# A change to a kernel

A Trainium2 kernel in raw Bass. Each change is traced through the code before it is run; then its result is given, and at the end why.

## The inputs

From the reference program:

~~~python
D_MODEL = 1024
BATCH = 1
SEQ = 512
DEPTH = 1
CTX_LEN = 256
GRID_W = 64
GDN_HEADS = 4
GDN_HEAD_DIM = 128
GDN_WIDTH = GDN_HEADS * GDN_HEAD_DIM
CONV_W = 5
CHUNK = 64
ROPE_BASE = 10000.0
NA_HEADS = 8
NA_HEAD_DIM = 64
NA_WIDTH = NA_HEADS * NA_HEAD_DIM
NA_ROWS = 8
NA_COLS = 16
MIX_WIDTH = GDN_WIDTH + NA_WIDTH
IN_COLS = 4 * GDN_WIDTH + 4 * GDN_HEADS + 3 * NA_WIDTH
N_EXPERTS = 16
CAPACITY_FACTOR = 2
D_EXPERT = 1024
EPS = 1e-6
DEPTH_2 = 2
N_META = 16
D_MIX = D_MODEL
D_POOL = D_MIX // 4
D_CONV = D_MIX // 4
D_RET = D_MIX - D_POOL - D_CONV
POOL_WINDOWS = (2, 4, 8, 16)
N_POOL_GROUPS = len(POOL_WINDOWS)
POOL_GROUP = D_POOL // N_POOL_GROUPS
CONV_WIDTH = 31
RET_HEADS = 4
RET_HEAD_DIM = D_RET // RET_HEADS
D_FF = ((8 * D_MODEL // 3 + 63) // 64) * 64
D_IN = D_POOL + 2 * D_CONV + 4 * D_RET
DEEPNORM_ALPHA = (2.0 * DEPTH_2) ** 0.25
DEEPNORM_BETA = (8.0 * DEPTH_2) ** -0.25
LN_EPS = 1e-5
_drawn_inputs = setup_inputs
def setup_inputs(seed=0):
    out = dict(first_inputs(seed))
    for name, value in second_inputs(seed + 1).items():
        if name != "x":
            out[name + "_2"] = value
    return out
def setup_inputs(seed=0):
    import zlib
    import numpy as np
    out = dict(_drawn_inputs(seed))
    spreads = {}
    factors = {'b_mod': 3.33,
     'norm_ffn': 2.715,
     'a_log': 3.447,
     'gdn_norm': 3.768,
     'na_rpb': 8.0,
     'pool_scale_2': 5.206,
     'conv_db_2': 8.0,
     'conv_ln_g_2': 6.159,
     'conv_ln_b_2': 8.0,
     'ret_gn_g_2': 5.336}
    for name, (base, spread) in spreads.items():
        noise = np.random.default_rng([zlib.crc32(name.encode()), seed]).standard_normal(out[name].shape)
        drawn = base * np.exp(spread * noise) if base else spread * noise
        out[name] = __import__('jax').numpy.asarray(drawn.astype(out[name].dtype))
    for name, factor in factors.items():
        out[name] = (out[name] * factor).astype(out[name].dtype)
    return out
~~~

## The kernel

This version passes the check below. Parts that the changes do not touch are left out, as marked.

~~~python
import numpy as np
import concourse.bass as bass
from concourse import mybir
from contextlib import ExitStack
F32 = mybir.dt.float32
F32R = mybir.dt.float32r
U32 = mybir.dt.uint32
ALU = mybir.AluOpType
ACT = mybir.ActivationFunctionType
AX = mybir.AxisListType
P = 128
D = 1024
DK = D // P
T, TC = 512, 256
TT, TCT, NT = T // P, TC // P, (T + TC) // P
HG, DH = 4, 128
HN, DN = 8, 64
GRID = 64
# ... lines 19 to 27 left out
SLOT = 4096
RING = 6
RING1 = 3
NE, CAP = 16, 64
NL, NMETA = 2, 16
L = T + NMETA
LH = L // 2
DFF = 2752
FT = -(-DFF // P)
W13C = FT // 2
GROUPS = [(0, 6), (6, 8), (14, FT - 14)]
# ... lines 39 to 43 left out
RH, RD = 4, 128
LN_EPS = 1e-5
# ... lines 46 to 74 left out
    row = np.floor(tok / GRID)[:, :, None] * inv
# ... lines 76 to 96 left out
    scale = float(RD) ** -0.5
# ... lines 98 to 103 left out
        for half in range(2):
# ... lines 105 to 109 left out
        for half in range(2):
# ... lines 111 to 114 left out
    out, at = {}, 0
# ... lines 116 to 119 left out
class Map:
    def __init__(self, arena, start, end, base=0):
        self.arena, self.at, self.end, self.base = arena, start, end, base
    def take(self, *shape):
        n = int(np.prod(shape))
        assert self.at + n <= self.end, (self.at, n, self.end)
        v = self.arena[:, self.at - self.base:self.at - self.base + n]
        self.at += n
        if len(shape) == 2:
            v = v.rearrange("p (a b) -> p a b", a=shape[0])
        elif len(shape) == 3:
            v = v.rearrange("p (a b c) -> p a b c", a=shape[0], b=shape[1])
        return v
# ... lines 133 to 140 left out
        at = sorted(s.num for s in self.held)
# ... lines 142 to 156 left out
        def sem(name):
            return ctx.enter_context(nc.semaphore(name))
        TOTAL = 53100
        arena_at = -(-nc.sbuf_base // 32) * 32
        arena = nc.alloc_sbuf_tensor_at("arena", [P, TOTAL], F32, offset=arena_at)
        PS = ctx.enter_context(nc.psum_tensor("PS", [P, 8, 512], F32))
# ... lines 163 to 165 left out
        E = dict(nc=nc, A=A, out=out, sem=sem, arena=arena, PS=PS, slots=slots, arrived=arrived,
                 used=used, TOTAL=TOTAL, arena_at=arena_at,
                 low=nc.alloc_sbuf_tensor_at("low", [P, RING * SLOT], F32, offset=arena_at))
        HIGH = RING * SLOT
        E["high"] = nc.alloc_sbuf_tensor_at("high", [P, TOTAL - HIGH], F32, offset=arena_at + 4 * HIGH)
# ... lines 171 to 177 left out
def first_block(E):
    nc, A, arena, PS, slots = (E[k] for k in ("nc", "A", "arena", "PS", "slots"))
    sem = PhaseSems(nc)
# ... lines 181 to 184 left out
    B.at = RING * SLOT + HT_AT
    C = {k: tab[:, a:a + n] for k, (a, n) in o1.items()}
# ... lines 187 to 192 left out
    B.at = ht_at + DK * NT * P
# ... lines 194 to 197 left out
        view = nc.alloc_sbuf_tensor_at(name, [P, n], F32R, offset=E["arena_at"] + 4 * at)
# ... lines 199 to 222 left out
    S = Map(arena, RING1 * SLOT, RING * SLOT)
# ... lines 224 to 233 left out
    part = Map(arena, rest_at + 2 * SLOT, E["TOTAL"]).take(2, 512)
# ... lines 235 to 249 left out
    OUTROW = [None, None, GT1, SH2, A2, GT2]
# ... lines 251 to 294 left out
        nc.vector.tensor_tensor(dg[:, a:b, :], over(C["ident"], b - a), spread(rstd[:, a:b], P), ALU.mult).then_inc(dg_sb, 1)
# ... lines 296 to 301 left out
    with nc.Block("modulate") as block:
# ... lines 303 to 328 left out
            def turned(u):
                t = XORD[u]
                act.wait_ge(tr_ps, 2 * u + 2)
                nc.scalar.activation(hg[:, 4:8, (t - TCT) * P:(t - TCT + 1) * P], PS[:, 5 + 2 * (u % 2), :].rearrange("p (a b) -> p a b", a=4),
                                     ACT.Copy).then_inc(tr_a, 1)
# ... lines 334 to 352 left out
            def turned(u):
                for half in range(2):
                    if u >= 2:
                        pe.wait_ge(tr_a if half else tr_v, u - 1)
                    turned_half(u, half, 4 + 2 * (u % 2) + half)
# ... lines 358 to 373 left out
        def _(dve):
            def turned(u):
                t = XORD[u]
                dve.wait_ge(tr_ps, 2 * u + 1)
                nc.vector.tensor_copy(hg[:, 0:4, (t - TCT) * P:(t - TCT + 1) * P],
                                      PS[:, 4 + 2 * (u % 2), :].rearrange("p (a b) -> p a b", a=4)).then_inc(tr_v, 1)
# ... lines 380 to 409 left out
def attention(E, V):
    nc, A, arena, PS, slots = (E[k] for k in ("nc", "A", "arena", "PS", "slots"))
    sem = V["sem"]
    used, C, yT, sm = E["used"], V["C"], V["yT"], V["sm"]
# ... lines 414 to 421 left out
    S = Map(arena, V["ctx_at"] + SLOT, RING * SLOT)
    BIASN, SCN = 2, 3
    W = TC + KEYS
    bias = S.take(BIASN, 2 * W)
# ... lines 426 to 431 left out
    nmx, rs, rr = sm[:, 0:8], sm[:, 8:16], sm[:, 16:24]
# ... lines 433 to 439 left out
    OUTROW, part, part_late, sel, nffn, shT, a1T = (V[k] for k in ("OUTROW", "part", "part_late", "sel", "nffn", "shT", "a1T"))
# ... lines 441 to 464 left out
        return nc.scalar.activation(o, i, ACT.Identity, bias=shT[:, k, x:x + 1], scale=a1T[:, k, x:x + 1])
# ... lines 466 to 481 left out
        u, half = TT + c, int(done is tr_a)
# ... lines 483 to 488 left out
    with nc.Block("na_project") as block:
# ... lines 490 to 506 left out
        def _(pe):
            def mod_row(g):
                first, second = mod_step(g)
# ... lines 510 to 516 left out
            def mod_piece(g):
                first, second = mod_step(g)
# ... lines 519 to 597 left out
        def _(dve):
# ... lines 599 to 611 left out
            for g in range(len(groups)):
# ... lines 613 to 616 left out
                if g == 2:
                    for half in range(2):
                        dve.wait_ge(ch_a, half + 1)
                        ks = slice(4 * half, 4 * half + 4)
                        nc.vector.tensor_tensor(hc_lo[:, ks, :], hc[:, ks, :], hc_hi[:, ks, :].bitcast(F32), ALU.subtract).then_inc(cl_v, 1)
                first, second = mod_step(g)
                if second is not None:
                    dve.wait_ge(mod_ps, second - M0 + 1)
                    row = row_home(second)
# ... lines 626 to 646 left out
        def _(act):
# ... lines 648 to 654 left out
            for g in range(len(groups)):
# ... lines 656 to 665 left out
                if g == 2:
                    for half in range(2):
                        act.wait_ge(tr_a if half else tr_v, NT)
                        ks = slice(4 * half, 4 * half + 4)
# ... lines 670 to 675 left out
    sem = attend_sem
# ... lines 677 to 683 left out
    def turned(e):
        return PS[:, 4 + e, :]
# ... lines 686 to 692 left out
    with nc.Block("na_attend") as block:
        @block.sync
        def _(sp):
            V["sem"].clear(sp)
# ... lines 697 to 735 left out
                            last = nc.tensor.transpose(turned(e)[:, t * P:(t + 1) * P], sc[:, j % SCN, e * W + t * P:e * W + (t + 1) * P], C["ident"])
# ... lines 737 to 756 left out
        def _(dve):
            for i in range(N + LAG + 2):
                if i < N:
# ... lines 760 to 763 left out
                    for e in range(2):
                        nc.vector.tensor_tensor_reduce(out=sc[:, i % SCN, e * W:(e + 1) * W], in0=scores(i, e), in1=bias[:, i % BIASN, e * W:(e + 1) * W],
                                                       scale=-1.0, scalar=3e38, op0=ALU.add, op1=ALU.min,
# ... lines 767 to 825 left out
    V["sem"].release()
# ... lines 827 to 832 left out
def delta_rule(E, V):
    nc, A, arena, PS, slots = (E[k] for k in ("nc", "A", "arena", "PS", "slots"))
    sem = PhaseSems(nc)
    used, C, yT, sm = E["used"], V["C"], V["yT"], V["sm"]
# ... lines 837 to 843 left out
    S = Map(arena, RING1 * SLOT, RING * SLOT)
# ... lines 845 to 863 left out
        sem(x) for x in ("tk_ps", "tk_sb", "sq_sb", "ss_sb", "nrm_ready", "nrm_sqrt", "tok_ready", "pad_zero"))
# ... lines 865 to 872 left out
    trs = ([("T", "k", t) for t in tiles["k"]] + [("T", "q", t) for t in tiles["q"]] +
           [("B", "k", t) for t in tiles["k"]] + [("T", "v", t) for t in tiles["v"]] +
           [("B", "q", t) for t in tiles["q"]])
# ... lines 876 to 1031 left out
                nc.tensor.matmul(dst, C["ident"][r, r], C["ident"][r, r], start=True, stop=False)
# ... lines 1033 to 1133 left out
                        last = nc.tensor.transpose(PS[:, 4 + u % 4, m * P:(m + 1) * P], src, C["ident"])
# ... lines 1135 to 1532 left out
                    last = nc.tensor.transpose(PS[:, FBANK[t], h * P:(h + 1) * P], o_at[t][:, h * P:(h + 1) * P], C["ident"])
# ... lines 1534 to 1648 left out
def experts(E, V):
    nc, A, arena, PS, slots = (E[k] for k in ("nc", "A", "arena", "PS", "slots"))
    sem = PhaseSems(nc)
    used, arrived, C, yT, sm = E["used"], E["arrived"], V["C"], V["yT"], V["sm"]
# ... lines 1653 to 1657 left out
    def plain(name, at, *shape):
        n = int(np.prod(shape))
        return nc.alloc_sbuf_tensor_at(name, [P, n], F32, offset=E["arena_at"] + 4 * at)[:, :].rearrange("p (a n) -> p a n", a=shape[0])
    ht_end = V["ht_at"] + DK * NT * P
    S = Map(arena, -(-(RING * SLOT + sum(offsets(table1())[0]["fold"])) // 8) * 8, ht_end)
# ... lines 1663 to 1700 left out
        sem(x) for x in ("ht_ps", "ht_sb", "lg_ps", "lg_ready", "aff_e", "aff_done", "aft_ps", "aft_sb", "code_done",
                         "ct_ps", "code_zero"))
    def load_expert_chunk(sp, n, s):
        sp.dma_start(slots[s], A["wts"][bass.ds(W1N + RING * n + s, 1), :, :].rearrange("a p n -> (a p) n")).then_inc(arrived[s], 16)
    with nc.Block("route") as block:
# ... lines 1706 to 1737 left out
        def _(pe):
# ... lines 1739 to 1759 left out
            def turned(t):
                pe.wait_ge(h2_done, YORD.index(t) + 1)
                for half in range(2):
                    for i in range(4):
                        k = half * 4 + i
                        last = nc.tensor.transpose(PS[:, 4 * half + t, i * P:(i + 1) * P], h2[:, t, k * P:(k + 1) * P], C["ident"])
                    last.then_inc(ht_ps, 1)
# ... lines 1767 to 1797 left out
                last = nc.tensor.transpose(PS[0:NE, 5, t * P:(t + 1) * P], aff[:, t, :], C["ident"])
            last.then_inc(aft_ps, 1)
            for _ in range(15):
                nc.tensor.matmul(PS[:, 7, :], C["ident"], h2T[:, 0, :], start=True, stop=True)
            pe.wait_ge(code_done, 1)
            for t in range(TT):
                last = nc.tensor.transpose(PS[:, 6, t * P:(t + 1) * P], code[:, t * P:(t + 1) * P], C["ident"])
            last.then_inc(ct_ps, 1)
        @block.scalar
        def _(act):
# ... lines 1808 to 1814 left out
            def turned(n):
                t = YORD[n]
                for half in range(2):
                    act.wait_ge(ht_ps, 2 * n + half + 1)
                    nc.scalar.activation(h2T[:, half * 4:half * 4 + 4, t * P:(t + 1) * P], heads(PS[:, 4 * half + t, :]), ACT.Copy).then_inc(ht_sb, 1)
# ... lines 1820 to 1931 left out
    tab2, res, lnin = E["tab2"], E["res"], E["lnin"]
# ... lines 1933 to 1937 left out
    shift, total, mean, scale, low_term = (S0.take(TT) for _ in range(5))
    S0.at = -(-S0.at // 8) * 8
# ... lines 1940 to 1943 left out
    S0.at = -(-S0.at // 8) * 8
# ... lines 1945 to 2039 left out
                    last = nc.tensor.transpose(PS[:, 2, t * P:(t + 1) * P], ow[:, t, :], C["ident"])
# ... lines 2041 to 2046 left out
                        last = nc.tensor.transpose(PS[:, 6 + half, f * P:(f + 1) * P], hid[:, c:c + P], C["ident"])
# ... lines 2048 to 2063 left out
                    last = nc.tensor.transpose(PS[:, 3, k * NMETA:(k + 1) * NMETA], meta[:, k * P:(k + 1) * P], C["ident"][0:NMETA, 0:NMETA])
# ... lines 2065 to 2305 left out
    at = 0
# ... lines 2307 to 2348 left out
def second_block(E):
    nc, A, PS, arrived = (E[k] for k in ("nc", "A", "PS", "arrived"))
    HIGH = RING * SLOT
    low, high = E["low"], E["high"]
    slots = [low[:, s * SLOT:(s + 1) * SLOT] for s in range(RAW)]
    sem = E["sem"]
    o2, n2 = offsets(table2())
    B, tab, res, lnin = E["high_map"], E["tab2"], E["res"], E["lnin"]
    C = {k: tab[:, a:a + n] for k, (a, n) in o2.items()}
# ... lines 2358 to 2360 left out
        t = nc.alloc_sbuf_tensor_at(name, [P, n], F32R, offset=E["arena_at"] + 4 * cols)
        return t[:, :].rearrange("p (a n) -> p a n", a=shape[0])
    B.at = -(-B.at // 8) * 8
    h_at = B.at
# ... lines 2365 to 2368 left out
    B.at = -(-B.at // 8) * 8
    g_at = B.at
# ... lines 2371 to 2373 left out
    M = Map(low, RAW * SLOT + 4 * HALF, RING * SLOT)
    hT = M.take(DK, L)
    sqT = hT
    M2 = Map(low, M.at, M.end)
    gs = M2.take(2, L)
    QN = L // 4
    s1_at = M2.at
    cq, dq, dsq, vq = (M2.take(QN) for _ in range(4))
# ... lines 2382 to 2393 left out
    sT = [hT.rearrange("p a n -> p (a n)")[:, KEY_COL[-1] * i:KEY_COL[-1] * (i + 1)] for i in (1, 0)]
    sq2 = [win2[:, i, 0:L] for i in range(2)]
    y_hi, y_lo = h_hi, h_lo
    def halves(ap):
        return ap.rearrange("p (a n) -> p a n", a=2)
    def bank(b, h=None):
        return PS[:, b:b + 2, 0:LH] if h is None else PS[:, b + h, 0:LH]
    def final(l, w):
        return l == NL - 1 and w == 1
    def toks(ap, fin):
        return ap[:, NMETA:] if fin else halves(ap)
    def sums(b, fin):
        return PS[:, b, :] if fin else bank(b)
    def part(ap, h):
        return ap if h is None else ap[:, h * LH:(h + 1) * LH]
    class Sig:
        def __init__(self, name, per, first=0, held=None):
            self.sem, self.per, self.first = held or sem(name), per, first
        def wait(self, eng, l, n):
            eng.wait_ge(self.sem, n if l is None else l * self.per + (self.first + n))
    class LnSig:
        def __init__(self, name, per, first=0):
            self.per, self.sig = per, Sig(name, 3 * per, first)
            self.sem = self.sig.sem
        def wait(self, eng, l, uu, n):
            self.sig.wait(eng, l, n if l is None else uu * self.per + n)
    TO_CENTRE = {None: [4, 5, 0, 1, 6, 2, 3, 7], False: [4, 0, 1, 2, 3], True: [0, 1, 2, 3]}
    SQUARES = [4, 5, 0, 1, 6, 2, 3, 7]
    UNITS = [(m, None) for m in range(4)] + [(m, h) for h in range(2) for m in range(4, DK)]
    NU_LN = len(UNITS)
    SQUARED = [(4, 0), (5, 0), (0, None), (1, None), (2, None), (6, 0), (3, None), (7, 0)] + [(m, 1) for m in range(4, DK)]
    C_BANK, R_BANK, S_BANK, E_BANK, I_BANK = 4, 6, 7, (5, 6), (4, 7)
    FIRST_ORDER = ([("hi", 0, k, (0,)) for k in range(5)] + [("sums", 1), ("hi", 0, 5, (0,))] + [("hi", 0, k, (1,)) for k in range(6)] +
# ... lines 2427 to 2429 left out
    ln_cp, ln_cs, ln_cb = (LnSig(x, 1) for x in ("ln_cp", "ln_cs", "ln_cb"))
    ln_ep, ln_vp, ln_e, ln_r, ln_i = (LnSig(x, 2) for x in ("ln_ep", "ln_vp", "ln_e", "ln_r", "ln_i"))
    ln_eb, ln_b = LnSig("ln_eb", 2), LnSig("ln_b", 2)
    ln_es = LnSig("ln_es", 4)
    ln_d = LnSig("ln_d", len(TO_CENTRE[True]))
    ln_q = LnSig("ln_q", len(SQUARED))
# ... lines 2436 to 2441 stand in the diff
        return l is not None and not last_norm(l, uu)
    def summed(eng, l, uu, m, h=None):
        if l is None:
            return
        n = UNITS.index((m, h)) + 1 if halved(l, uu) else m + 1
        if uu == 1:
            wo_sb.wait(eng, l, n)
        else:
            dn_sb.wait(eng, l, (uu // 2) * DN + 2 * DK + n)
    def centred(eng, l, uu, k, h=None):
        order = TO_CENTRE[None if l is None else halved(l, uu)]
        if k in order:
            ln_d.wait(eng, l, uu, order.index(k) + 1)
        else:
            summed(eng, l, uu, k, h)
    def quads(b, at, x, first, last, mean="mean_d", js=range(4)):
        for j in js:
            mm = nc.tensor.matmul(PS[32 * j:32 * j + 32, b, at:at + QN], C[mean][:, 0:32], x[:, j * QN:(j + 1) * QN], start=first, stop=last)
        return mm
    def spread_quads(b, q):
        for j in range(4):
            mm = nc.tensor.matmul(PS[:, b + j // 2, j % 2 * QN:(j % 2 + 1) * QN], C["pick"][:, j * P:(j + 1) * P], q, start=True, stop=True)
        return mm
    def spread_half(b, q, h):
        r = slice(64 * h, 64 * h + 64)
        for j in (2 * h, 2 * h + 1):
            mm = nc.tensor.matmul(PS[:, b, j % 2 * QN:(j % 2 + 1) * QN], C["pick"][r, j * P:(j + 1) * P], q[r, :], start=True, stop=True)
# ... lines 2469 to 2475 stand in the diff
             (4, 1, 4): of_half("square", range(4), None) + of_half("square", range(4, DK), 0) + of_half("rest", range(4, DK), 0),
             (5, 1, 6): [("mean", 0), ("inverse", 0)]}
    def ln_half_pe(pe, l, uu, work):
        for kind, k, *h in [(*w, None)[:3] for w in work]:
            h = h[0] if h else None
            if kind == "first":
                summed(pe, l, uu, k)
                last = quads(R_BANK, 0, res[:, k, :], k == 0, k == 3)
                if k == 3:
                    last.then_inc(ln_cp.sem, 1)
            elif kind == "spread":
                ln_cs.wait(pe, l, uu, 1)
                spread_quads(C_BANK, cq).then_inc(ln_cb.sem, 1)
            elif kind == "rest":
                centred(pe, l, uu, k, h)
                last = quads(R_BANK, 256, res[:, k, :], k == 4, k == DK - 1, js=range(4) if h is None else (2 * h, 2 * h + 1))
                if k == DK - 1:
                    last.then_inc(ln_ep.sem, 1)
            elif kind == "square":
                ln_q.wait(pe, l, uu, SQUARED.index((k, h)) + 1)
                last = quads(S_BANK, 0, sqT[:, k, :], k == 0, k == DK - 1, js=range(4) if h is None else (2 * h, 2 * h + 1))
                if k == DK - 1:
                    last.then_inc(ln_vp.sem, 1)
            elif kind == "mean":
                ln_es.wait(pe, l, uu, 2 * k + 2)
                spread_half(E_BANK[k], dq, k).then_inc(ln_eb.sem, 1)
# ... lines 2502 to 2540 stand in the diff
        return lnin[:, DK:] if l is None else pr["ln_b"][:, uu * DK:(uu + 1) * DK]
    def params(eng, l, uu):
# ... lines 2543 to 2553 stand in the diff
        def half_scaled(h, k):
            x = part(res[:, k, :], h)
            nc.vector.scalar_tensor_tensor(x, x, ln_gain(l, uu)[:, k:k + 1], PS[:, I_BANK[h], 0:LH], ALU.mult, ALU.mult).then_inc(ln_n.sem, 1)
        def variance(h):
            r = slice(64 * h, 64 * h + 64) if halved(l, uu) else slice(0, P)
# ... lines 2559 to 2565 stand in the diff
            nc.vector.reciprocal(vq[r, :], vq[r, :]).then_inc(ln_i.sem, 1)
        if last_norm(l, uu):
            for m in range(5):
                evacuate(m)
            nc.vector.drain()
            ln_cb.wait(dve, l, uu, 1)
            for m, after in ((5, (4,)), (6, (0, 1)), (7, (2, 3))):
                minus(m)
                for k in after:
                    minus(k).then_inc(ln_d.sem, 1)
                nc.vector.drain()
                evacuate(m)
        else:
# ... lines 2579 to 2581 left out
            ln_cb.wait(dve, l, uu, 1)
            for m, after in ((4, (5, 6, 7)), (5, (0, 1, 2)), (6, (3,)), (7, ())):
                if m == 4:
                    minus(4)
                    nc.vector.drain()
                evacuate(m, 0)
                for k in after:
                    if k < 4:
                        minus(k).then_inc(ln_d.sem, 1)
                    else:
# ... lines 2592 to 2613 stand in the diff
        ln_b.wait(dve, l, uu, 1)
        for k in range(DK):
            half_scaled(0, k)
            if k + 2 < DK:
                half_minus(0, k + 2)
                nc.vector.drain()
            if halved(l, uu) and k in (1, 3, 6):
                evacuate({1: 5, 3: 6, 6: 7}[k], 1)
        if halved(l, uu):
            variance(1)
            inverse(1)
        ln_eb.wait(dve, l, uu, 2)
# ... lines 2626 to 2628 left out
        ln_b.wait(dve, l, uu, 2)
        for k in range(DK):
            half_scaled(1, k)
            if k + 2 < DK:
                half_minus(1, k + 2)
# ... lines 2634 to 2652 stand in the diff
        def full_copy(h, k):
# ... lines 2654 to 2670 stand in the diff
        split(1)
        high_part(0, 0)
        high_part(0, 1)
        full_copy(0, 0)
        square(5, 1)
# ... lines 2676 to 2680 left out
        square(6, 1)
# ... lines 2682 to 2686 left out
        square(7, 1)
# ... lines 2688 to 2694 left out
        for k in range(DK):
            high_part(1, k)
            if k:
                full_copy(1, k - 1)
        full_copy(1, DK - 1)
# ... lines 2700 to 2705 stand in the diff
            nc.gpsimd.tensor_tensor(part(h_lo[:, k, :], h), part(hT[:, k, :], h), part(h_hi[:, k, :], h).bitcast(F32),
                                    ALU.subtract).then_inc(ln_lp.sem, 1)
        split(0)
        split(1)
        for k in range(DK):
# ... lines 2711 to 2716 left out
    def first_features(dve):
        for k in range(DK):
            nc.vector.tensor_scalar(res[:, k, NMETA:], PS[:, k, :], lnin[:, k:k + 1], lnin[:, DK + k:DK + k + 1], ALU.mult, ALU.add).then_inc(ln_n.sem, 1)
        for k in range(DK):
            ln_h.wait(dve, None, 0, k + 1)
            nc.vector.tensor_tensor(h_lo[:, k, :], res[:, k, :], h_hi[:, k, :].bitcast(F32), ALU.subtract).then_inc(ln_lp.sem, 1)
        nc.vector.drain().then_inc(ln_lp.sem, DK)
        for i in range(4):
            w_h.wait(dve, None, i + 1)
            _, raw, hi, lo = piece(i)
            nc.vector.tensor_tensor(lo, raw, hi.bitcast(F32), ALU.subtract).then_inc(w_lp.sem, 1)
    def first_high(act):
        for k in range(DK):
            ln_n.wait(act, None, 0, k + 1)
            nc.scalar.activation(h_hi[:, k, :], res[:, k, :], ACT.Copy).then_inc(ln_h.sem, 1)
        nc.scalar.drain().then_inc(ln_h.sem, DK)
        nc.scalar.activation(ashift, lnin[:, 0:DK], ACT.Copy, scale=0.0)
    def scale_res(act, l, uu, ks=range(DK)):
        nc.scalar.drain()
        for k in ks:
            nc.scalar.activation(res[:, k, :], res[:, k, :], ACT.Identity, scale=ALPHA, bias=ashift[:, k:k + 1]).then_inc(ah_sb.sem, 1)
    w_h, w_lv, w_lp = Sig("w_h", NS, held=E["w_h"]), Sig("w_lv", sum(ON_VECTOR)), Sig("w_lp", NS - sum(ON_VECTOR))
# ... lines 2739 to 2741 left out
    def landed(eng, l, c):
        eng.wait_ge(arrived[c % RAW], 16 * (base + c // RAW + 1) if l is None else
                    l * (16 * LAYC // RAW) + 16 * (base + c // RAW + 1))
    def piece(i):
        c, at, n, e, x = PIECES[i % NS]
# ... lines 2747 to 2765 left out
    def split_pool(pool, l, i):
# ... lines 2767 to 2776 left out
        nc.gpsimd.tensor_tensor(lo, raw, hi.bitcast(F32), ALU.subtract).then_inc(w_lp.sem, 1)
    def split_vector(dve, l, i):
        _, raw, hi, lo = piece(i)
        w_h.wait(dve, l, i + 1)
        nc.vector.tensor_tensor(lo, raw, hi.bitcast(F32), ALU.subtract).then_inc(w_lv.sem, 1)
    def low_done(eng, l, i):
        more, j = divmod(i, NS)
        w_l = w_lv if ON_VECTOR[j] else w_lp
        w_l.wait(eng, l, more * w_l.per + sum(x == ON_VECTOR[j] for x in ON_VECTOR[:j + 1]))
    def blocks_of(l, f):
        c, at, _, _, _ = PIECES[FIRST_ITEM[f]]
# ... lines 2788 to 2798 left out
    def weight_sum_3(dve, l, f):
        c, (a11, a12, a21, a22) = blocks_of(l, f)
        ws_sb.wait(dve, l, 4 * f + 1)
        nc.vector.tensor_tensor(a21, a11, a21, ALU.subtract).then_inc(ws_sb.sem, 1)
    def weight_sum_2(dve, l, f):
# ... lines 2804 to 2806 left out
        nc.vector.tensor_tensor(a11, key_sum, a11, ALU.subtract).then_inc(ws_sb.sem, 1)
# ... lines 2808 to 2820 left out
    def half_product(b, w, x, h, first, last):
        ts = half_tokens(h, True)
        for i, (wi, xi) in enumerate(((0, 0), (0, 1), (1, 0))):
            mm = nc.tensor.matmul(PS[:, b + h, ts.start - h * LH:LH], w[wi], x[xi][:, ts], start=(first and i == 0), stop=(last and i == 2))
        return mm
    def product(b, w, x, first, last, fin=False, hs=range(2), pairs=((0, 0), (0, 1), (1, 0))):
        for i, (wi, xi) in enumerate(pairs):
            ends = dict(start=(first and i == 0), stop=(last and i == len(pairs) - 1))
            if fin:
                mm = nc.tensor.matmul(PS[:, b, :], w[wi], x[xi][:, NMETA:], **ends)
                continue
            for h in hs:
                mm = nc.tensor.matmul(bank(b, h), w[wi], halves(x[xi])[:, h, :], **ends)
        return mm
    STACKED = ((0, 0), (0, 1))
    def first_three(pe, l, uu, i, fin=False):
# ... lines 2837 to 2890 left out
    DN = DK * len(GROUPS) + NU_LN - DK
    dn_ps, dn_sb = (Sig(x, 2 * DN) for x in ("dn_ps", "dn_sb"))
# ... lines 2893 to 2900 left out
    def in_hidden(x, fin):
        ks, h = {1: (0, 0), 3: (0, 1), 2: (4, 1), 4: (4, 0)}[x]
# ... lines 2903 to 2925 left out
    def hidden_sums_high(act, l, w, fin):
        for n, x in enumerate(SUM_ORDER):
            ks, ts = in_hidden(x, fin)
# ... lines 2929 to 2935 left out
    def hidden_sums_low(dve, l, w, fin):
        for n, x in enumerate(SUM_ORDER):
            ks, ts = in_hidden(x, fin)
# ... lines 2939 to 2945 left out
    def seven_pe(pe, l, w, g, f0, f, fin):
# ... lines 2947 to 2956 left out
        for i, (b, of) in enumerate(((x, (0, 0)), (z, (4, 0)), (x, 2), (y, 3), (x, 1), (y, 4), (x, (4, 1)))):
# ... lines 2958 to 2962 left out
            for k in range(4):
                if isinstance(of, tuple):
                    ts = tokens_of(of[1], fin)
                    xs = h_hi[:, of[0] + k, ts], h_lo[:, of[0] + k, ts]
                else:
                    ks, ts = in_hidden(of, fin)
# ... lines 2969 to 2975 left out
        fin = final(l, w)
# ... lines 2977 to 3027 left out
        fin = final(l, w)
# ... lines 3029 to 3132 left out
        fin = final(l, w)
# ... lines 3134 to 3250 left out
    done = []
# ... lines 3252 to 3551 left out
    def mix_dve(dve, l):
# ... lines 3553 to 3566 left out
        def gated(t):
            taken(dve, l, "cg", t)
            nc.vector.tensor_tensor(halves(u[:, t, CW - 1:]), halves(acc[:, t, :]), bank(unit_bank("ca", t)), ALU.mult).then_inc(u_v.sem, 1)
# ... lines 3570 to 3598 left out
        for t in range(2):
            nc.vector.tensor_tensor(halves(acc[:, t, :]), halves(acc[:, t, :]), bank(b), ALU.subtract).then_inc(cc_sb.sem, 1)
        nc.vector.drain().then_inc(u_v.sem, 1)
        made(dve, l, "cq", 0)
        nc.vector.tensor_scalar(mstat[2], PS[:, unit_bank("cq", 0), 0:QN], LN_EPS, None, ALU.add).then_inc(u_v.sem, 1)
        cr.wait(dve, l, 1)
        nc.vector.reciprocal(mstat[2], mstat[2]).then_inc(ci.sem, 1)
        made(dve, l, "cb", 0)
        b = unit_bank("cb", 0)
        for t in range(2):
            nc.vector.tensor_tensor(halves(acc[:, t, :]), halves(acc[:, t, :]), bank(b), ALU.mult).then_inc(cn_sb.sem, 1)
        nc.vector.drain().then_inc(u_v.sem, 1)
        def decayed(h, groups):
            span = L + P // 2 - NMETA
            dc, end = C["decay"][:, h * span:(h + 1) * span], C["decay_end"][:, 64 * h:64 * h + 64]
# ... lines 3614 to 3622 left out
        def group_eps(h):
            gv_ps.wait(dve, l, h + 1)
            nc.vector.tensor_scalar(mstat[h % 2], PS[:, GN_BANK[h], 0:QN], LN_EPS, None, ALU.add).then_inc(ge.sem, 1)
        def group_inverse(h):
            gr.wait(dve, l, h + 1)
            nc.vector.reciprocal(mstat[h % 2], mstat[h % 2]).then_inc(gi.sem, 1)
        def group_scale(h):
            gb_ps.wait(dve, l, h + 1)
            nc.vector.tensor_tensor(halves(qT[:, h, :]), halves(qT[:, h, :]), bank(GN_BANK[h]), ALU.mult).then_inc(gz.sem, 1)
            nc.vector.drain()
            x = toks(qT[:, h, :], last_layer(l))
            nc.vector.scalar_tensor_tensor(x, x, pr["gn"][:, h:h + 1], toks(sg[:, h, :], last_layer(l)), ALU.mult, ALU.mult).then_inc(gy_sb.sem, 1)
# ... lines 3635 to 3653 left out
        nc.vector.tensor_tensor(y_lo[:, DK - 1, :], ymix[DK - 1], y_hi[:, DK - 1, :].bitcast(F32), ALU.subtract).then_inc(yl_v.sem, 1)
        def evacuate(m, h=None):
            wo_ps.wait(dve, l, UNITS.index((m, h)) + 1)
            ah_sb.wait(dve, l, DK + m + 1)
            fin = last_layer(l)
            if h is None:
                x = toks(res[:, m, :], fin)
                nc.vector.tensor_tensor(x, x, sums(OUT_BANK[m], fin), ALU.add).then_inc(wo_sb.sem, 1)
            else:
                ts = half_tokens(h, fin)
# ... lines 3664 to 3677 stand in the diff
            for n in range(RAW, NL * LAYC):
                l0, c0 = divmod(n - RAW, LAYC)
                for v, w_l in ((True, w_lv), (False, w_lp)):
# ... lines 3681 to 3693 stand in the diff
            for l in range(NL):
                ffn_pe(pe, l, 0)
# ... lines 3696 to 3715 stand in the diff
            split_act(act, None, 3)
            for l in range(NL):
                ffn_act(act, l, 0)
                par_in.wait(act, l, 16)
                for uu, first in enumerate((S_MIX, S_FFN2, NS)):
                    ln_act(act, l, uu, lambda z: split_act(act, l, first + z))
                    if uu == 0:
# ... lines 3723 to 3731 stand in the diff
            for l in range(NL):
                ffn_pool(pool, l, 0)
                ln_pool(pool, l, 0, lambda z: split_pool(pool, l, S_MIX + z))
                mix_pool(pool, l)
                ln_pool(pool, l, 1, lambda z: split_pool(pool, l, S_FFN2 + z))
                ffn_pool(pool, l, 1)
                ln_pool(pool, l, 2, lambda z: split_pool(pool, l, NS + z))
        @block.vector
        def _(dve):
            first_features(dve)
            for l in range(NL):
# ... lines 3743 to 3751 stand in the diff
    def tiles(m, c0, nt):
        return m[:, c0:c0 + nt * P].reshape(-1, P, nt, P).transpose(1, 2, 0, 3)
    def tile_list(m, starts):
        return np.concatenate([tiles(m, c, 1) for c in starts], 1).reshape(P, len(starts) * D)
    for i in range(NE // 2):
        b = W1N + 2 * RING * i
        for j in range(2):
            for half in range(2):
                both = [cols(f[name][0, 2 * i + j], half * 512, 512) for name in ("w_gate", "w_up")]
                down = cols(f["w_down"][0, 2 * i + j], half * 512, 512)
                for x in range(2):
                    rows = slice(4 * x, 4 * x + 4)
# ... lines 3764 to 3767 left out
    for l in range(NL):
        at = W1N + WEN + LAYC * l
        for kind, name in enumerate(("ffn1", "ffn2")):
# ... lines 3771 to 3780 left out
            for f0, nf in GROUPS:
# ... lines 3782 to 3793 left out
        w[b + 4] = np.concatenate([cols(wi, 1792 + 256 * j, 256).reshape(P, HALF) for j in range(2)], 1)
        w[b + 5] = tile_list(wi, [gc + t * P for t in range(4)])
        for j in range(2):
            w[b + 6 + j] = tiles(f["w_out_2"][l], j * 512, 4).reshape(P, SLOT)
def lay_out_second(f, a):
# ... lines 3799 to 3804 stand in the diff
        pool = np.zeros((2, P, P), np.float32)
        for g in range(4):
            h = 64 * (g % 2)
            pool[g // 2, h:h + 64, h:h + 64] = f["pool_w_2"][l, g]
        rows.append(np.concatenate([
            feat(f["ln_g_2"][l]), feat(f["ln_b_2"][l]), feat(f["pool_scale_2"][l]), feat(f["conv_db_2"][l]),
# ... lines 3811 to 3814 left out
def lay_out(I):
    f = {k: np.asarray(v) for k, v in I.items()}
    w = np.zeros((W1N + WEN + NL * LAYC, P, SLOT), np.float32)
# ... lines 3818 to 3827 left out
    a["cvec"] = np.concatenate([f["c"].reshape(DK, P).T, f["c_ctx"].reshape(DK, P).T], 1)
    row = np.arange(P)[:, None] % 32
    a["sel"] = np.concatenate([np.broadcast_to(row == 16 * j, (P, P)) for j in range(2)], 1)
    for k in ("b_mod", "norm_ffn", "gdn_norm", "final_norm"):
        a[k] = f[k].reshape(-1)
    a["norm_mix"] = f["norm_mix"].reshape(DK, P).T
    a["x"], a["ctx"] = f["x"][0], f["ctx"][0]
    a["x_cols"] = f["x"][0].reshape(ROWS, GRID, D).transpose(1, 0, 2).reshape(T, D)
# ... lines 3836 to 3844 left out
        at = toe[:, :, NCOL * t:NCOL * (t + 1), KCOL[t]:KCOL[t] + KEYS // ROWS][:, rel]
# ... lines 3846 to 3868 left out
~~~

## The check

Each version is built for the chip and then run in the instruction-level simulator with its race detector on. The run must end, and the outputs must be finite and agree with the reference within bounds. A version can fail by a data race, a semaphore race, a deadlock, NaN or inf, wrong values, a read of memory that it has not written, or a refusal by the build. The simulator fills memory that was never written with NaN and refuses most reads of bytes that still belong to an earlier tile. The race detector takes semaphore waits and drains, with what follows from them, as order. Queue order serves between TensorE's matmuls and transposes, except in the row-tile case below; on another engine it does not order a compute instruction's write after an earlier compute instruction's read, whatever the distance. It also counts as data races, when nothing orders them, two engines on one PSUM bank and 32-partition quadrant, reads included; two matmuls from different row tiles of one tiling mode into one bank and quadrant; and two Pool instructions in which different Q7 cores both read or both write the same 16 partitions, the cores being counted from each operand's start partition. A wait on an engine's compute instruction covers its earlier compute instructions. Most reads of SBUF or PSUM bytes last written under another tensor's name are refused, padding included.

## Change 1, to the kernel above

~~~diff
--- before.py
+++ after.py
@@ -2436,6 +2436,11 @@
     ln_f = LnSig("ln_f", 2 * DK)
     ln_n = LnSig("ln_n", 2 * DK, DK)
     ln_h, ln_lp = (LnSig(x, 2 * DK, 2 * DK) for x in ("ln_h", "ln_lp"))
+    def plain(name, at, *shape):
+        n = int(np.prod(shape))
+        return nc.alloc_sbuf_tensor_at(name, [P, n], F32, offset=E["arena_at"] + 4 * at)[:, :].rearrange("p (a n) -> p a n", a=shape[0])
+    fo_a, fo_v, stored = sem("fo_a"), sem("fo_v"), sem("stored")
+    ot = Map(high, g_at, E["TOTAL"], HIGH).take(TT, D)
     def last_norm(l, uu):
         return l == NL - 1 and uu == 2
     def halved(l, uu):
@@ -2469,7 +2474,7 @@
         return mm
     LN_WORK = {(1, 0): [("first", 0)], (2, 0): [("first", 1)], (3, 0): [("first", 2)], (4, 0): [("first", 3)], (4, 1): [("spread", 0)],
                (6, 0): [("rest", 4), ("square", 4), ("rest", 5)], (6, 1): [("square", 5), ("square", 0)],
-               (7, 0): [("rest", 6), ("square", 1)], (7, 1): [("square", 6), ("square", 2)], "end": [("square", 3), ("rest", 7), ("square", 7)]}
+               (7, 0): [("rest", 6), ("square", 1)], (7, 1): [("square", 6), ("square", 2)], "end": [("square", 3)]}
     def of_half(kind, ks, h):
         return [(kind, k, h) for k in ks]
     HOOKS = {(3, None, 2): [("first", 0), ("first", 1)], (4, 0, 3): [("first", 2), ("first", 3)], (5, 0, 1): [("spread",)],
@@ -2502,39 +2507,77 @@
             else:
                 ln_i.wait(pe, l, uu, k + 1)
                 spread_half(I_BANK[k], vq, k).then_inc(ln_b.sem, 1)
+    def token_quads(b, at, x, first, last):
+        for t in range(TT):
+            s = NMETA + t * P
+            mm = nc.tensor.matmul(PS[32 * t:32 * t + 32, b, at:at + P], C["mean_d"][:, 0:32], x[:, s:s + P], start=first, stop=last)
+        return mm
     def ln_pe(pe, l, uu, at):
-        sb = R_BANK
         for kind, k in LN_WORK.get(at, ()):
             if kind == "first":
                 summed(pe, l, uu, k)
-                last = quads(sb, 0, res[:, k, :], k == 0, k == 3)
+                last = token_quads(R_BANK, 0, res[:, k, :], k == 0, k == 3)
                 if k == 3:
                     last.then_inc(ln_cp.sem, 1)
             elif kind == "spread":
                 ln_cs.wait(pe, l, uu, 1)
-                spread_quads(C_BANK, cq).then_inc(ln_cb.sem, 1)
+                for t in range(TT):
+                    last = nc.tensor.matmul(PS[:, C_BANK, t * P:(t + 1) * P], C["pick"][:, t * P:(t + 1) * P], cq[:, 0:P], start=True, stop=True)
+                last.then_inc(ln_cb.sem, 1)
             elif kind == "rest":
                 centred(pe, l, uu, k)
-                last = quads(sb, 256, res[:, k, :], k == 4, k == DK - 1)
+                last = token_quads(R_BANK, 256, res[:, k, :], k == 4, k == DK - 1)
                 if k == DK - 1:
                     last.then_inc(ln_ep.sem, 1)
             else:
                 ln_q.wait(pe, l, uu, SQUARES.index(k) + 1)
-                last = quads(sb + 1, 0, sqT[:, k, :], k == SQUARES[0], k == SQUARES[-1])
+                last = token_quads(S_BANK, 0, sqT[:, k, :], k == SQUARES[0], k == SQUARES[-1])
                 if k == SQUARES[-1]:
                     last.then_inc(ln_vp.sem, 1)
-        if at == "end" and l is None:
-            ln_es.wait(pe, l, uu, 2)
-            for h in range(2):
-                spread_half(E_BANK[h], dq, h).then_inc(ln_eb.sem, 1)
-            ln_i.wait(pe, l, uu, 1)
-            for h in range(2):
-                spread_half(I_BANK[h], vq, h).then_inc(ln_b.sem, 1)
-        elif at == "end":
-            ln_es.wait(pe, l, uu, 2)
-            spread_quads(C_BANK, dq).then_inc(ln_eb.sem, 1)
-            ln_i.wait(pe, l, uu, 1)
-            spread_quads(R_BANK, vq).then_inc(ln_b.sem, 1)
+    xg_p, xg_v, rows_in, vt_ps, rs_sb, fo_ps = (sem(x) for x in ("xg_p", "xg_v", "rows_in", "vt_ps", "rs_sb", "fo_ps"))
+    xg = plain("xg", h_at + DK * L, DK, T)
+    gain_row, shift_row = (plain(x, h_at + i * D, 1, D)[:, 0, :] for i, x in enumerate(("gain_row", "shift_row")))
+    rs = dsq[:, 0:TT]
+    GAINED = [4, 5, 0, 1, 6, 2, 3]
+    FILLED = [(t, half) for half in range(2) for t in range(TT)]
+    ROW_BANK = dict(zip(FILLED, (1, 3, 5, C_BANK, 0, 2, R_BANK, S_BANK)))
+    ON_ACT = [(1, 0), (3, 0), (2, 1)]
+    def out_pe(pe, l):
+        uu = 2
+        def turned(ts, ks):
+            for t in ts:
+                for k in ks:
+                    nc.tensor.matmul(PS[:, ROW_BANK[t, k // 4], k % 4 * P:(k % 4 + 1) * P], xg[:, k, t * P:(t + 1) * P], C["ident"],
+                                     start=(k % 4 == 0), stop=False, is_transpose=True)
+        def filled(t, half):
+            r, at = slice(32 * t, 32 * t + 1), slice(half * 512, (half + 1) * 512)
+            on_act = (t, half) in ON_ACT
+            last = nc.tensor.matmul(PS[:, ROW_BANK[t, half], :], dq[r, 0:P], gain_row[r, at], start=False, stop=not on_act)
+            if on_act:
+                last = nc.tensor.matmul(PS[:, ROW_BANK[t, half], :], vq[r, 0:P], shift_row[r, at], start=False, stop=True)
+            last.then_inc(fo_ps, 1)
+        ln_pe(pe, l, uu, "end")
+        pe.wait_ge(xg_p, len(GAINED))
+        turned((0, 1), range(4))
+        centred(pe, l, uu, DK - 1)
+        token_quads(R_BANK, 256, res[:, DK - 1, :], False, True).then_inc(ln_ep.sem, 1)
+        turned((2, 3), range(4))
+        ln_q.wait(pe, l, uu, DK)
+        token_quads(S_BANK, 0, sqT[:, DK - 1, :], False, True).then_inc(ln_vp.sem, 1)
+        turned((0, 1), range(4, DK - 1))
+        pe.wait_ge(xg_v, 1)
+        turned((0, 1), (DK - 1,))
+        ln_es.wait(pe, l, uu, 2)
+        turned((2,), range(4, DK))
+        pe.wait_ge(rows_in, 32)
+        filled(0, 0)
+        ln_r.wait(pe, l, uu, 1)
+        nc.tensor.transpose(PS[:, S_BANK, 0:P], vq[:, 0:P], C["ident"]).then_inc(vt_ps, 1)
+        for t, half in FILLED[1:-1]:
+            filled(t, half)
+        pe.wait_ge(rs_sb, 1)
+        turned((3,), range(4, DK))
+        filled(3, 1)
     def ln_gain(l, uu):
         return lnin[:, 0:DK] if l is None else pr["ln_g"][:, uu * DK:(uu + 1) * DK]
     def ln_shift(l, uu):
@@ -2543,11 +2586,10 @@
         if l is not None and uu == 0:
             par_in.wait(eng, l, 16)
     def ln_dve(dve, l, uu, evacuate):
+        fin = last_norm(l, uu)
+        QW = P if fin else QN
         def minus(k):
-            return nc.vector.tensor_tensor(halves(res[:, k, :]), halves(res[:, k, :]), bank(C_BANK), ALU.subtract)
-        def scaled(k):
-            nc.vector.scalar_tensor_tensor(halves(res[:, k, :]), halves(res[:, k, :]), ln_gain(l, uu)[:, k:k + 1], bank(R_BANK),
-                                           ALU.mult, ALU.mult).then_inc(ln_n.sem, 1)
+            return nc.vector.tensor_tensor(toks(res[:, k, :], fin), toks(res[:, k, :], fin), sums(C_BANK, fin), ALU.subtract)
         def half_minus(h, k):
             x = part(res[:, k, :], h)
             nc.vector.tensor_tensor(x, x, PS[:, E_BANK[h], 0:LH], ALU.subtract)
@@ -2559,7 +2601,7 @@
             n = h if halved(l, uu) else 0
             ln_vp.wait(dve, l, uu, n + 1)
             ln_es.wait(dve, l, uu, 2 * n + 2)
-            nc.vector.scalar_tensor_tensor(vq[r, :], PS[r, S_BANK, 0:QN], LN_EPS, dsq[r, :], ALU.add, ALU.subtract).then_inc(ln_e.sem, 1)
+            nc.vector.scalar_tensor_tensor(vq[r, 0:QW], PS[r, S_BANK, 0:QW], LN_EPS, dsq[r, 0:QW], ALU.add, ALU.subtract).then_inc(ln_e.sem, 1)
         def inverse(h):
             r = slice(64 * h, 64 * h + 64) if halved(l, uu) else slice(0, P)
             ln_r.wait(dve, l, uu, (h if halved(l, uu) else 0) + 1)
@@ -2592,22 +2634,24 @@
                         minus(k)
                 nc.vector.drain()
         params(dve, l, uu)
+        if last_norm(l, uu):
+            centred(dve, l, uu, DK - 1)
+            nc.vector.tensor_scalar(xg[:, DK - 1, :], res[:, DK - 1, NMETA:], ln_gain(l, uu)[:, DK - 1:DK], None, ALU.mult).then_inc(xg_v, 1)
+            variance(0)
+            dve.wait_ge(vt_ps, 1)
+            nc.vector.reciprocal(rs, PS[:, S_BANK, 0:P].rearrange("p (t r) -> p t r", t=TT)[:, :, 0]).then_inc(rs_sb, 1)
+            dve.wait_ge(rs_sb, 1)
+            for n, (t, half) in enumerate(FILLED):
+                if (t, half) not in ON_ACT:
+                    at = slice(half * 512, (half + 1) * 512)
+                    dve.wait_ge(fo_ps, n + 1)
+                    nc.vector.scalar_tensor_tensor(ot[:, t, at], PS[:, ROW_BANK[t, half], :], rs[:, t:t + 1], shift_row[:, at], ALU.mult, ALU.add).then_inc(fo_v, 1)
+            return
         variance(0)
         if halved(l, uu):
             evacuate(4, 1)
         inverse(0)
         ln_eb.wait(dve, l, uu, 1)
-        if last_norm(l, uu):
-            minus(0)
-            minus(1)
-            nc.vector.drain()
-            ln_b.wait(dve, l, uu, 1)
-            for k in range(DK):
-                scaled(k)
-                if k + 2 < DK:
-                    minus(k + 2)
-                    nc.vector.drain()
-            return
         half_minus(0, 0)
         half_minus(0, 1)
         nc.vector.drain()
@@ -2634,19 +2678,23 @@
                 nc.vector.drain()
     def ln_act(act, l, uu, split):
         shift = ln_shift(l, uu)
+        QW = P if last_norm(l, uu) else QN
         def square(k, h=None):
             centred(act, l, uu, k, h)
-            nc.scalar.activation(part(sqT[:, k, :], h), part(res[:, k, :], h), ACT.Square).then_inc(ln_q.sem, 1)
+            if last_norm(l, uu):
+                nc.scalar.activation(sqT[:, k, NMETA:], res[:, k, NMETA:], ACT.Square).then_inc(ln_q.sem, 1)
+            else:
+                nc.scalar.activation(part(sqT[:, k, :], h), part(res[:, k, :], h), ACT.Square).then_inc(ln_q.sem, 1)
         def moments(h):
             r = slice(64 * h, 64 * h + 64) if halved(l, uu) else slice(0, P)
             nc.scalar.drain()
             ln_ep.wait(act, l, uu, h + 1)
-            nc.scalar.activation(dq[r, :], PS[r, R_BANK, 256:256 + QN], ACT.Copy).then_inc(ln_es.sem, 1)
-            nc.scalar.activation(dsq[r, :], PS[r, R_BANK, 256:256 + QN], ACT.Square).then_inc(ln_es.sem, 1)
+            nc.scalar.activation(dq[r, 0:QW], PS[r, R_BANK, 256:256 + QW], ACT.Copy, scale=-1.0 if last_norm(l, uu) else 1.0).then_inc(ln_es.sem, 1)
+            nc.scalar.activation(dsq[r, 0:QW], PS[r, R_BANK, 256:256 + QW], ACT.Square).then_inc(ln_es.sem, 1)
         def root(h):
             r = slice(64 * h, 64 * h + 64) if halved(l, uu) else slice(0, P)
             ln_e.wait(act, l, uu, h + 1)
-            nc.scalar.activation(vq[r, :], vq[r, :], ACT.Sqrt).then_inc(ln_r.sem, 1)
+            nc.scalar.activation(vq[r, 0:QW], vq[r, 0:QW], ACT.Sqrt).then_inc(ln_r.sem, 1)
         def high_part(h, k):
             ln_n.wait(act, l, uu, h * DK + k + 1)
             nc.scalar.activation(part(h_hi[:, k, :], h), part(res[:, k, :], h), ACT.Identity, bias=shift[:, k:k + 1]).then_inc(ln_h.sem, 1)
@@ -2654,17 +2702,16 @@
             nc.scalar.activation(part(hT[:, k, :], h), part(res[:, k, :], h), ACT.Identity, bias=shift[:, k:k + 1]).then_inc(ln_f.sem, 1)
         nc.scalar.activation(dq[:, 0:1], C["ident"][:, 0:1], ACT.Sqrt)
         ln_cp.wait(act, l, uu, 1)
-        nc.scalar.activation(cq, PS[:, R_BANK, 0:QN], ACT.Copy, scale=2.0).then_inc(ln_cs.sem, 1)
+        nc.scalar.activation(cq[:, 0:QW], PS[:, R_BANK, 0:QW], ACT.Copy, scale=2.0).then_inc(ln_cs.sem, 1)
         for k, h in SQUARED[0:8] if halved(l, uu) else [(k, None) for k in SQUARES]:
             square(k, h)
         moments(0)
         root(0)
         if last_norm(l, uu):
-            for k in range(DK):
-                ln_n.wait(act, l, uu, k + 1)
-                nc.scalar.activation(hT[:, k, :], res[:, k, :], ACT.Identity, bias=shift[:, k:k + 1]).then_inc(ln_f.sem, 1)
-                if k >= DK - TT:
-                    out_rows(act, k - (DK - TT))
+            act.wait_ge(rs_sb, 1)
+            for t, half in ON_ACT:
+                act.wait_ge(fo_ps, FILLED.index((t, half)) + 1)
+                nc.scalar.activation(ot[:, t, half * 512:(half + 1) * 512], PS[:, ROW_BANK[t, half], :], ACT.Copy, scale=rs[:, t:t + 1]).then_inc(fo_a, 1)
             return
         split(0)
         square(4, 1)
@@ -2700,6 +2747,9 @@
         nc.scalar.activation(ashift, shift, ACT.Copy, scale=ALPHA)
     def ln_pool(pool, l, uu, split):
         if last_norm(l, uu):
+            for k in GAINED:
+                centred(pool, l, uu, k)
+                nc.gpsimd.tensor_scalar(xg[:, k, :], res[:, k, NMETA:], ln_gain(l, uu)[:, k:k + 1], None, ALU.mult).then_inc(xg_p, 1)
             return
         def low(h, k):
             ln_f.wait(pool, l, uu, h * DK + k + 1)
@@ -3664,14 +3714,6 @@
                 x = res[:, m, ts]
                 nc.vector.tensor_tensor(x, x, PS[:, OUT_BANK[m] + h, ts.start - h * LH:LH], ALU.add).then_inc(wo_sb.sem, 1)
         ln_dve(dve, l, 1, evacuate)
-    fo_ps, fo_a, fo_v, stored = sem("fo_ps"), sem("fo_a"), sem("fo_v"), sem("stored")
-    ot = Map(high, g_at, E["TOTAL"], HIGH).take(TT, D)
-    def turned(t, k, b):
-        s = NMETA + t * P
-        return nc.tensor.transpose(PS[:, b + t, k % 4 * P:(k % 4 + 1) * P], hT[:, k, s:s + P], C["ident"])
-    def out_rows(act, t):
-        act.wait_ge(fo_ps, t + 1)
-        nc.scalar.activation(ot[:, t, 0:512], PS[:, t, :], ACT.Copy).then_inc(fo_a, 1)
     with nc.Block("layers") as block:
         @block.sync
         def _(sp):
@@ -3681,13 +3723,15 @@
                     sp.wait_ge(w_l.sem, l0 * w_l.per + sum(p[0] <= c0 and x == v for p, x in zip(PIECES, ON_VECTOR)))
                 sz = CSIZE[n % LAYC]
                 sp.dma_start(slots[n % RAW][:, 0:sz], A["wts"][W1N + WEN + n, :, 0:sz]).then_inc(arrived[n % RAW], 16)
-            for half, done in enumerate((fo_a, fo_v)):
-                for t in range(TT):
-                    if half and t % 2 == 0:
-                        sp.wait_ge(fo_a, TT + t // 2 + 1)
-                    else:
-                        sp.wait_ge(done, (t // 2 if half else t) + 1)
-                    sp.dma_start(E["out"][t * P:(t + 1) * P, half * 512:(half + 1) * 512], ot[:, t, half * 512:(half + 1) * 512]).then_inc(stored, 16)
+            dn_ps.wait(sp, NL - 1, DN + DK * (len(GROUPS) - 1) + 1)
+            for row, which in ((gain_row, "gain"), (shift_row, "shift")):
+                sp.dma_start(row, A[f"last_{which}"].partition_broadcast(P)).then_inc(rows_in, 16)
+            for n, (t, half) in enumerate(FILLED):
+                if (t, half) in ON_ACT:
+                    sp.wait_ge(fo_a, ON_ACT.index((t, half)) + 1)
+                else:
+                    sp.wait_ge(fo_v, n + 1 - sum(FILLED.index(x) < n for x in ON_ACT))
+                sp.dma_start(E["out"][t * P:(t + 1) * P, half * 512:(half + 1) * 512], ot[:, t, half * 512:(half + 1) * 512]).then_inc(stored, 16)
             sp.wait_ge(stored, 32 * TT)
         @block.tensor
         def _(pe):
@@ -3696,20 +3740,7 @@
                 par_in.wait(pe, l, 16)
                 mix_pe(pe, l)
                 ffn_pe(pe, l, 1)
-            ln_pe(pe, NL - 1, 2, "end")
-            for k in range(4):
-                ln_f.wait(pe, NL - 1, 2, k + 1)
-                for t in range(TT):
-                    last = turned(t, k, 0)
-                    if k == 3:
-                        last.then_inc(fo_ps, 1)
-            ln_n.wait(pe, NL - 1, 2, DK)
-            for k in range(4, DK):
-                ln_f.wait(pe, NL - 1, 2, k + 1)
-                for t in range(TT):
-                    last = turned(t, k, 4)
-                    if k == DK - 1:
-                        last.then_inc(fo_ps, 1)
+            out_pe(pe, NL - 1)
         @block.scalar
         def _(act):
             first_high(act)
@@ -3723,9 +3754,6 @@
                         mix_act(act, l)
                     elif uu == 1:
                         ffn_act(act, l, 1)
-            for t in (0, 2):
-                act.wait_ge(fo_ps, TT + t + 1)
-                nc.scalar.activation(ot[:, t, 512:], PS[:, 4 + t, :], ACT.Copy).then_inc(fo_a, 1)
         @block.gpsimd
         def _(pool):
             w_lp.wait(pool, None, 4)
@@ -3743,9 +3771,6 @@
                 ffn_dve(dve, l, 0)
                 mix_dve(dve, l)
                 ffn_dve(dve, l, 1)
-            for t in (1, 3):
-                dve.wait_ge(fo_ps, TT + t + 1)
-                nc.vector.tensor_copy(ot[:, t, 512:], PS[:, 4 + t, :]).then_inc(fo_v, 1)
 def cols(w, c0, n):
     return w[:, c0:c0 + n].reshape(-1, P, n).transpose(1, 0, 2)
 def lay_out_rest(f, w):
@@ -3799,6 +3824,7 @@
     a["tab2"] = np.concatenate(list(table2().values()), 1)
     feat = lambda v: v.reshape(-1, P).T
     a["ln_in"] = np.concatenate([feat(f["ln_in_g_2"]), feat(f["ln_in_b_2"])], 1)
+    a["last_gain"], a["last_shift"] = f["ln_g_2"][-1, 2], f["ln_b_2"][-1, 2]
     a["meta"] = f["meta_2"].reshape(NMETA, D)
     rows = []
     for l in range(NL):
~~~

### Trace

1. Inventory in diff order.
- Names: `plain` is added, and `ot` and the `fo_*`/`stored` semaphores are created earlier.
- LN_WORK "end" keeps only square 3.
- `token_quads` replaces `quads` in `ln_pe`. C_BANK (4) is used as one bank. The closing spreads are removed.
- `out_pe` adds `xg`, `gain_row`, `shift_row`, `rs` and semaphores xg_p, xg_v, rows_in, vt_ps, rs_sb, fo_ps.
- `ln_dve`: width QW, new last-norm tail.
- `ln_act`: width QW, `dq` negated, last tail copies three output halves.
- `ln_pool`: seven gained rows.
- Sync: two row loads and eight stores. Old output loops are removed. Layout gains `last_gain` and `last_shift`.

2. Statistics. `token_quads` writes `PS[32*t:32*t+32, b, at:at+P]` from columns `NMETA+t*P`. For t=0 they are 16..143, for t=3 they are 400..527, with L=528. All 128 partitions of R_BANK 0:128 are written before `cq[:, 0:QW]` is copied. The spread puts token block t in bank 4 at t*128. `toks(res, True)` and `sums(4, True)` are both 512 wide and match. `minus` no longer touches the meta columns, and no later last-norm line reads them. `cq` has QN=132 columns, enough for 128.

3. Does any accumulation lose its start or stop? R_BANK 256 starts at k=4, then takes 5 and 6 in the hooks, and 7 in `out_pe` with `False, True`. S_BANK runs 4,5,0,1,6,2,3, then 7. ln_ep and ln_vp are incremented once each, by the k=7 calls; the loop's own increments for k=7 cannot fire, since LN_WORK no longer names 7. Transposes in between go to banks 1, 3, 5 and 4, so no start clears banks 6 or 7.

4. Mathematics. The first four rows' sum over D is subtracted doubled, so those four rows sum to zero and the rest gives the true residual mean e. `dq` = -e, `vq` = std after root. `xg` = gain*x. `filled` adds `dq[r]`×`gain_row[r]`, giving gain*(x-e). On the ACT path `vq[r]`×`shift_row[r]` adds std*shift, then scale `rs` = 1/std. On the DVE path the op is PS*rs + shift. Both equal the layer norm. The `vq` transpose puts token t*128+p at partition p, column 32t; `[:, :, 0]` picks exactly those. Layout `ln_g_2[-1, 2]` is the same triple that `uu * DK` selects at uu=2.

5. Do the transposes into one bank accumulate properly? For t=0, half 0, k=0 starts and clears bank 1; k=1..3 land on other columns with bits clear, so they overwrite. The Trainium skill's PSUM page says matmuls without first_mm add where bits are set, and that an fp32 transpose did set them. `filled` then adds over 512 columns. For half 1, k=4 starts and k=7 comes later under xg_v, with no start in that bank between. This holds.

6. Row tiles. `filled(t)` has K=1 at partition 32t, a 32-row tile. Could two such tiles meet in one bank? Banks by t: 0→1,0; 1→3,2; 2→5,6; 3→4,7. No bank gets two. The dq and vq products in one bank share r. The 128-row transposes are another tiling mode. Start partition 96 is among the starts that the tensor page permits.

7. Bank reuse. Banks 1 and 3 are written once xg_p reaches 7. Pool's last gained row, k=3, waits on ln_d 5, which precedes `evacuate(7)` on DVE. Can the unit-7 bank be 1 or 3? The down-product banks are left out. Printed `bank(b)` takes b and b+1, while final `product` and `sums` use only b. Pair starts of 0 and 2 would leave 1 and 3 free, and ROW_BANK uses 0 and 2 only after `centred(pe, l, uu, DK - 1)`. This stays a residual risk. Banks 5 and 4 follow that wait; every `minus` read of bank 4 precedes `evacuate(7)`.

8. Banks 6 and 7. `turned((2,), range(4, DK))` follows ln_es 2, after both R_BANK reads on ACT. The `vq` transpose into bank 7 follows ln_r, hence ln_e, hence the variance read. `turned((3,), ...)` follows rs_sb, incremented by the reciprocal that reads bank 7. Closed.

9. SBUF overlays. `gain_row` and `shift_row` take columns h_at to h_at+2047, over what appears to be `h_hi`. The load waits for dn_ps at DN+17, the first down unit of the last group. DN = 24+4 = 28 and the final ffn adds 24 units, so 17 is reached. That unit contracts the whole group, so its up products, and the ACT/DVE sums that PE waited on, have finished. `xg` lies over the low half, 4096 columns against 4224, and is written after centring, which itself follows last-group down products. Exact placement of `h_lo` is left out. Both views are written and read under their own names.

10. `rs` is `dsq[:, 0:TT]`: the variance read of dsq and the later write are both DVE, where the queue does not order them. The chain ln_e → ACT root → ln_r → PE → vt_ps → `dve.wait_ge(vt_ps, 1)` does. DVE and ACT then wait on rs_sb before reading. rows_in reaches 32 only with both loads landed, and DVE's shift_row read follows fo_ps.

11. Cycle test. PE k=7 statistics need Pool's seven gained rows (which need DVE's centring and evacuations), evacuate and square 7; ACT moments need ln_ep; DVE gives xg_v before variance; variance needs ln_vp and ln_es, both given before PE waits on ln_r. PE gives vt_ps before it waits on rs_sb. SP's row loads need only dn_ps. No cycle.

12. Counts. ACT waits for fo_ps 2, 4 and 7. DVE waits for 1, 3, 5, 6 and 8, giving fo_v 1..5. SP asks fo_v 1, 2, 3, 4, 5 at n = 0, 2, 4, 5, 7 and fo_a 1, 2, 3. Eight stores give 128 = 32*TT. `ot` overlays hidden data; its writes follow fo_ps, behind every down product on PE.

13. Operands. Pool `tensor_scalar` is SBUF only, all from partition 0. The DVE op has one PSUM input. `res` is not written after the centring each reader waits on: 5 and 6 use `summed`, where the subtraction precedes evacuation. The removed `l is None` ending has no printed caller, since the first norm is `first_features`. Five semaphores are added; the total cannot be formed.

14. Weighing: no fault follows from the printed lines. The riskiest new access is the transpose into banks 1 and 3 during `evacuate(7)`; final sums reading only bank b argue for it, though unseen lines decide it. Next is the row load over `h_hi`, closed by `dn_ps.wait(sp, NL - 1, DN + DK * (len(GROUPS) - 1) + 1)`. The forecast is a pass.

Verdict before the run: it passes the check (chance of passing: 80 in 100).

### Result

The version passed the check. It also gave the right result on a Trainium2 chip.

## Why change 1 passed

A near version failed with a data race:

~~~text
RaceCondition: Single-core race (core 0)
READ(high_51) without proper synchronization with prior op WRITE(high_51) which is DVE instruction #2742, but this READ is only synchronized with DVE instructions through #2741.
Prior Instruction I-34858 : DVE TensorScalarPtr wait:S[dn_ps]>=108 out=[dt.float32@high_51_set+8290:[[28524, 128], [1, 512]]] in=[dt.float32@PS_set+1024:[[4096, 128], [1, 512]], 0.5, dt.float32@high_51_set+8290:[[28524, 128], [1, 512]]] op0=AluOpType.mult reverse0=False op1=AluOpType.add reverse1=False apply_transpose=False is_tensor_scalar_addr=False is_scalar_tensor_tensor=True is_tensor_tensor_scan=False negate_second_output=False  update:S[dn_sb]++1
[cut]
~~~

From that version to this one:

~~~diff
--- before.py
+++ after.py
@@ -2548,5 +2548,6 @@
             for t in ts:
                 for k in ks:
-                    nc.tensor.transpose(PS[:, ROW_BANK[t, k // 4], k % 4 * P:(k % 4 + 1) * P], xg[:, k, t * P:(t + 1) * P], C["ident"])
+                    nc.tensor.matmul(PS[:, ROW_BANK[t, k // 4], k % 4 * P:(k % 4 + 1) * P], xg[:, k, t * P:(t + 1) * P], C["ident"],
+                                     start=(k % 4 == 0), stop=False, is_transpose=True)
         def filled(t, half):
             r, at = slice(32 * t, 32 * t + 1), slice(half * 512, (half + 1) * 512)
@@ -2635,4 +2636,5 @@
         params(dve, l, uu)
         if last_norm(l, uu):
+            centred(dve, l, uu, DK - 1)
             nc.vector.tensor_scalar(xg[:, DK - 1, :], res[:, DK - 1, NMETA:], ln_gain(l, uu)[:, DK - 1:DK], None, ALU.mult).then_inc(xg_v, 1)
             variance(0)
~~~

The place most easily broken is the new Vector read of `res[:, DK - 1, NMETA:]` that fills `xg[:, DK - 1, :]`. In the last-norm branch the loop ends with `evacuate(m)` for m = 7, and no `nc.vector.drain()` follows. The very row just written is read next on the same engine. `centred(dve, l, uu, DK - 1)` keeps it right: 7 is not in `TO_CENTRE[False]`, so `summed` waits on `dn_sb` for 56 + 28 + 16 + 8 = 108, the count that the row-7 evacuation completes.

The near version lacks that line. The two versions differ also in the start and stop flags of the `turned` transposes, but those flags do not order the Vector read. The message names the earlier write, DVE #2742, a `TensorScalarPtr` waiting `S[dn_ps]>=108` and updating `S[dn_sb]++1`. That is the unit-7 evacuation: 56 + 28 + 16 + 8. The read was ordered only through #2741. The reader's own entry is cut. The other printed readers of row 7, in `square` and `out_pe`, already wait through `centred` for the same count, which leaves the `xg` instruction, the access that the added wait guards.

The message shows the missing order, and the Trainium skill's VectorE page states the rule: the DRAIN between Vector instructions does not make a same-engine read after write safe, whereas a semaphore does. The passing version's chip result is given. No chip result is given for the near version.

The trace in hindsight. The forecast was right, but no step examined the Vector read of row 7 or quoted its `centred` wait. Step 13 says only that `res` is not written after the centring each reader waits on, and step 14 ranks another access as the riskiest. Steps 10 and 12 close the `rs` reuse and the counts soundly. 

Step 7 guessed at left-out down-product banks. The message settles unit 7: it reads `PS_set+1024`, 512 wide, which is bank 2, so banks 1 and 3 are free of it. `ROW_BANK` uses bank 2 only after the tensor engine's row-7 wait. Step 9 rests on left-out lines for the place of `h_hi` and the last-group products. The pass supports its conclusion in the simulator.

To carry over. When a new Vector instruction reads a row that the same engine has just written, look for a semaphore wait or drain between the two. Count the wait's value up to that exact write.
